# A change to a kernel

A Trainium2 kernel in raw Bass. Each change is traced through the code before it is run; then its result is given, and at the end why.

## The inputs

From the reference program:

~~~python
D_MODEL = 1024
BATCH = 1
SEQ = 1024
DEPTH = 1
N_MIXERS = 2
N_HYENA_LAYERS = (DEPTH + N_MIXERS - 1) // N_MIXERS
N_NA_LAYERS = DEPTH // N_MIXERS
GRID_W = 64
RMS_EPS = 1e-6
HY_SHORT_CONV = 3
HY_EMB_DIM = 33
HY_N_BANDS = (HY_EMB_DIM - 1) // 2
HY_FILTER_WIDTH = 64
HY_FAST_DECAY_PCT = 0.3
HY_SLOW_DECAY_PCT = 1.5
HY_DECAY_TARGET = 1e-2
NA_HEADS = 16
NA_HEAD_DIM = D_MODEL // NA_HEADS
NA_KH = 8
NA_KW = 16
FFN_HIDDEN = -(-8 * D_MODEL // (3 * 256)) * 256
CTX_LEN = 256
GLA_HEADS = 4
GLA_DK = 128
GLA_DV = 256
GLA_KW = GLA_HEADS * GLA_DK
GLA_VW = GLA_HEADS * GLA_DV
GATE_RANK = 16
GATE_NORM = 16.0
CHUNK = 64
ROPE_BASE = 10000.0
POOL_WINDOWS = (2, 4, 8, 16)
POOL_GROUPS = 4
POOL_W = D_MODEL
POOL_GW = POOL_W // POOL_GROUPS
EPS = 1e-6
IN_SPLITS = (GLA_KW, GLA_KW, GLA_VW, GLA_VW, GATE_RANK, GATE_RANK, POOL_W, POOL_W, D_MODEL, D_MODEL)
D_IN = 2 * GLA_KW + 2 * GLA_VW + 2 * GATE_RANK + 2 * POOL_W + 2 * D_MODEL
_drawn_inputs = setup_inputs
def setup_inputs(seed=0):
    out = dict(first_inputs(seed))
    for name, value in second_inputs(seed + 1).items():
        if name != "x":
            out[name + "_2"] = value
    return out
def setup_inputs(seed=0):
    import zlib
    import numpy as np
    out = dict(_drawn_inputs(seed))
    spreads = {}
    factors = {'norm_mix': 2.866,
     'norm_ffn': 10.955,
     'norm_final': 7.892,
     'hy_b_in': 3.208,
     'hy_conv_b': 3.071,
     'hy_f_b1': 8.0,
     'hy_f_b2': 8.0,
     'hy_f_b3': 8.0,
     'hy_f_freq': 8.0,
     'hy_decay': 3.054,
     'b_mod_2': 4.713,
     'hy_b_out': 8.0,
     'ctx_2': 3.375,
     'gla_norm_g_2': 5.334,
     'pool_scale_2': 5.01}
    for name, (base, spread) in spreads.items():
        noise = np.random.default_rng([zlib.crc32(name.encode()), seed]).standard_normal(out[name].shape)
        drawn = base * np.exp(spread * noise) if base else spread * noise
        out[name] = __import__('jax').numpy.asarray(drawn.astype(out[name].dtype))
    for name, factor in factors.items():
        out[name] = (out[name] * factor).astype(out[name].dtype)
    return out
~~~

## The kernel

This version passes the check below. Parts that the changes do not touch are left out, as marked.

~~~python
from contextlib import ExitStack
import numpy as np
import concourse.bass as bass
from concourse import mybir
F32 = mybir.dt.float32
F32R = mybir.dt.float32r
ACT = mybir.ActivationFunctionType
ALU = mybir.AluOpType
ds = bass.ds
P = 128
D = 1024
T = 1024
KT = D // P
# ... lines 14 to 23 left out
N1, N2 = 128, 16
HALF = N1 // 2
GROUPS = 16
# ... lines 27 to 79 left out
        self.eng, self.sem, self.n, self.base = eng, sem, 0, 0
# ... lines 81 to 83 left out
    def wait(self, but=0):
# ... lines 85 to 93 left out
def program(nc, d, out):
    ctx = ExitStack()
    with ctx:
        base = -(-nc.sbuf_base // 64) * 64
        def at(name, shape, offset, dt=F32):
            return nc.alloc_sbuf_tensor_at(name, shape, dt, offset=offset)
        def sem(name):
            return ctx.enter_context(nc.semaphore(name))
# ... lines 102 to 107 left out
        RH = o_wl + 8192
        RA = RH + 65536
        RX = RA + 65536
        RT = RX + 32768
        assert o_small + 568 <= o_raw and RT + 18880 <= nc.sbuf_usable_end
        K = 1024
# ... lines 114 to 128 left out
        X = at("X", [P, KT, T], RX)
        TT = [at(f"T{i}", [P, T], RT + 4 * K * i) for i in range(4)]
        feat = at("feat", [66, T], RA + 32 * K)
        fa = at("fa", [P, T], RA + 36 * K)
        fu = at("fu", [P, T], RA + 40 * K)
        fh = at("fh", [P, T], RA + 44 * K)
# ... lines 135 to 141 stand in the diff
        dec = at("dec", [P, T], RX + 4 * K)
        hb = at("hb", [P, N2, HALF], RX + 8 * K)
        tap = [at(f"tap{u}", [P, T], RX + 12 * K + 4 * K * u) for u in range(2)]
        gsp = [at(f"gsp{u}", [P, T], RX + 20 * K + 4 * K * u) for u in range(2)]
        gacc = at("gacc", [P, T], RX + 28 * K)
        hbs = [at(f"hbs{u}", [P, N1], RT + 16896 + 512 * u) for u in range(2)]
        S = at("S", [P, KT, T], RA)
# ... lines 149 to 154 left out
        sn = [at(f"sn{u}", [P, KT, HALF], RH + 2 * K * u) for u in range(2)]
        st_ = [at(f"st{u}", [HALF, T], RH + 4 * K + 4 * K * u) for u in range(2)]
        sa = [at(f"sa{u}", [P, T], RH + 12 * K + 4 * K * u) for u in range(2)]
        kf = [at(f"kf{u}", [P, 5, P], RX + 2560 * u) for u in range(3)]
        bs = [at(f"bs{u}", [P, T], RX + 8 * K + 4 * K * u) for u in range(2)]
        bg = [at(f"bg{u}", [P, T], RX + 16 * K + 4 * K * u) for u in range(2)]
        ga = [at(f"ga{u}", [P, 512], RX + 24 * K + 2 * K * u) for u in range(2)]
        gb = [at(f"gb{u}", [P, 512], RX + 28 * K + 2 * K * u) for u in range(2)]
# ... lines 163 to 165 left out
        YB = at("YB", [P, N2, T], RH)
# ... lines 167 to 183 left out
        SIN = at("SIN", [P, T], RX)
        V = at("V", [P, NCH, DV], RX + 4 * K)
        VC = at("VC", [P, NCC, DV], RX + 12 * K)
        SR = [at("SRF", [P, NCH, DV], RX + 16 * K), at("SRB", [P, NCH, DV], RX + 24 * K)]
        SCO = TT[0:2]
        OE, SZA, SGA = [KD[0], KD[1]], BB, ROT
# ... lines 190 to 193 left out
        W_U = T + 2 * PAD
# ... lines 195 to 202 left out
        ps = [ctx.enter_context(nc.psum_tensor(f"ps{s}", [P, 2 * 512], F32)) for s in range(4)]
        def dram(name, shape):
            return nc.dram_tensor(name, shape, F32, kind="Internal").ap()
        g1 = dram("g1", [P, N2, T])
        s1 = dram("s1", [P, N2, T])
        xs = dram("xs", [D, T])
# ... lines 209 to 216 left out
        evac = [sem(f"evac{s}") for s in range(4)]
        act_chain, dve_chain = sem("act_chain"), sem("dve_chain")
        ended = {e: sem(f"ended_{e}") for e in ("pe", "act", "dve")}
        def slot(phase, u):
            return (J0[phase] + u) % 4
        def turn(phase, u, i=0, per=0):
            return (J0[phase] + u) // 4 + i * (per // 4)
        def barrier(eng, name, p):
            eng.drain().then_inc(ended[name], 1)
            for other in ("pe", "act", "dve"):
                if other != name:
                    eng.wait_ge(ended[other], p)
# ... lines 229 to 231 left out
        class NormSems:
            def __init__(self, tag, chain=True, split=True, tiles=True):
                self.sq, self.acc, self.r, self.rb = (sem(f"{x}_{tag}") for x in ("sq", "acc", "r", "rb"))
# ... lines 235 to 242 left out
        nf1 = NormSems("fin", chain=False, split=False)
        arg_made, sin_made, hb_zero = sem("arg_made"), sem("sin_made"), sem("hb_zero")
        hbs_made, decay_made, tap_sum = sem("hbs_made"), sem("decay_made"), sem("tap_sum")
        g1_out = [sem("g1_out0"), sem("g1_out1")]
        c_made, s_made = sem("c_made"), sem("s_made")
        sn_made = sem("sn_made")
        s1_out = [sem("s1_out0"), sem("s1_out1")]
        silu_c = sem("silu_c")
        mod_in = [sem(f"mod_in{m}") for m in range(4)]
        mod_used = sem("mod_used")
        spec_in = [sem("spec_in0"), sem("spec_in1")]
# ... lines 254 to 260 stand in the diff
        x_spilled, rot_in, cx_in = sem("x_spilled"), sem("rot_in"), sem("cx_in")
        gate_abs, gate_ln, wup_in = sem("gate_abs"), sem("gate_ln"), sem("wup_in")
        dif_made, exp_made, qk_made = sem("dif_made"), sem("exp_made"), sem("qk_made")
        kdc_made, colexp = sem("kdc_made"), sem("colexp")
# ... lines 265 to 279 left out
        def vcol(name, j=0):
            return vec[:, ds(VEC[name] + j, 1)]
# ... lines 282 to 291 left out
        def evac_at(h, u):
            return h * (HJ // 4) + (turn("heads", u) + 1)
        O_ORDER = (0, 4, 2, 3, 7, 6, 1, 5)
        STATE_JOBS = ((17, 0, range(0, 4)), (18, 1, range(4, NCH)), (19, 0, range(4, NCH - 1)), (20, 1, range(1, 4)))
        def heads_pe(pe, h, free, panel_mm):
            mm = nc.tensor.matmul
# ... lines 298 to 303 left out
            for u in range(2):
                begin(u)
                for c in range(2):
                    last = mm(p(u)[:, c * 512:(c + 1) * 512], wup_h[32 * u:32 * u + 16, :],
# ... lines 308 to 310 left out
            for u in range(2):
                last = mm(p(2)[:, u * 512:u * 512 + TC], wup_h[32 * u:32 * u + 16, :],
# ... lines 313 to 407 left out
        def heads_act(act, h, ch):
# ... lines 409 to 412 left out
            def copied(u, out_, in_, **kw):
                A_(out_, in_, ACT.Copy, **kw).then_inc(evac[slot("heads", u)], 1)
            for u, t in ((0, TT[0]), (1, TT[2])):
                act.wait_ge(aux_done, aux_at(h, u + 1))
                steady(act)
                A_(t[:, :], p(u)[:, :], ACT.Abs, bias=vcol(("b_gf", "b_gb")[u], h)).then_inc(gate_abs, 1)
# ... lines 419 to 494 left out
        def heads_dve(dve, h, ch):
# ... lines 496 to 506 left out
            V_.tensor_scalar(TT[1][:, :], p(0)[:, :], vcol("b_gf", h), 0.0, ALU.add, ALU.min).then_inc(ev(0), 1)
# ... lines 508 to 513 left out
            V_.tensor_scalar(TT[3][:, :], p(1)[:, :], vcol("b_gb", h), 0.0, ALU.add, ALU.min).then_inc(ev(1), 1)
# ... lines 515 to 648 left out
        def _(sp):
            for t, n in ((feat, "feat"), (fw1, "fw1")):
                sp.dma_start(t[:, :], d[n]).then_inc(feat_in, 16)
            def panel(n, s):
                sp.dma_start(wraw[:, s, :, :], d["panels"][ds(n, 1), :, :].rearrange("a p (k m) -> (a p) k m", k=8)
# ... lines 654 to 657 left out
            for k in range(4):
                sp.dma_start(X[:, 2 * k:2 * k + 2, :], xv[:, 2 * k:2 * k + 2, :]).then_inc(x_in[k], 16)
# ... lines 660 to 663 left out
            def panels(lo, hi):
                assert lo >= 2 and (hi - lo) % 2 == 0
                with sp.Fori(0, (hi - lo) // 2) as i:
                    for u in range(2):
                        n = lo + u + i * 2
                        sp.wait_ge(split_made, n - 1)
# ... lines 670 to 675 stand in the diff
                sp.dma_start(t[:, :], d[n]).then_inc(filt_in, 16)
# ... lines 677 to 683 stand in the diff
                    panel(i * 2 + (u + 6), u)
                    for j in range(2):
                        m = 2 * u + j
# ... lines 687 to 720 stand in the diff
            sp.dma_start(CX[:, :, :], d["ctxT"].rearrange("(k p) t -> p k t", p=P)).then_inc(cx_in, 16)
            panels(N0["up2"] + 2, N0["lrx"])
            sp.wait_ge(aux_done, A0["mix"] + 32)
            sp.dma_start(wup_h[:, :], d["wup"][:, 0:DK]).then_inc(wup_in, 16)
# ... lines 725 to 732 left out
            def head_stores(h):
                sp.wait_ge(aux_done, aux_at(h, 3))
                sp.dma_start(wup_h[:, :], d["wup"][:, ds(h * DK + DK, DK)]).then_inc(wup_in, 16)
                for e in range(2):
                    sp.wait_ge(on_made, h * 2 + (e + 1))
                    sp.dma_start(ond[ds(h * 2 + e, 1), :, :].rearrange("k p t -> (k p) t"), OE[e][:, :]
                                 ).then_inc(on_out[e], 16)
            for u in range(HP):
                sp.wait_ge(split_made, n + u - 1)
                panel(n + u, (n + u) % 2)
                if u == 2:
                    sp.wait_ge(nf1.h, KT)
                    sp.dma_start(xsv, X[:, :, :]).then_inc(x_spilled, 16)
# ... lines 746 to 754 left out
            panels(n, n + HP)
# ... lines 756 to 763 left out
            panels(n + 1, NPANELS)
# ... lines 765 to 792 left out
        def _(pe):
            mm = nc.tensor.matmul
# ... lines 795 to 808 left out
start=(q == 0 and w is whi and a == 0), stop=(q == nk - 1 and w is wlo))
# ... lines 810 to 827 left out
            def norm_spread(phase, n, r, width=T):
# ... lines 829 to 832 left out
                last.then_inc(n.rb, 1)
# ... lines 834 to 857 left out
            with pe.Fori(0, 2) as i:
                for q in range(4):
# ... lines 860 to 865 left out
                    for u in range(2):
                        p = begin(1 + u)
                        pe.wait_ge(hbs_made, g * 2 + (u + 1))
                        for c in range(2):
                            last = mm(p[:, c * 512:(c + 1) * 512], hbs[u][:, :], wtap[:, c * 512:(c + 1) * 512],
                                      start=True, stop=True)
                        last.then_inc(aux_done, 1)
                    for u in range(2):
                        p = begin(3 + u)
                        pe.wait_ge(evac[slot("mix", o + 1 + u)], turn("mix", o + 1 + u, i, 20) + 1)
                        for c in range(2):
                            last = mm(p[:, c * 512:(c + 1) * 512], cc("dft_g"), tap[u][:, c * 512:(c + 1) * 512],
                                      start=True, stop=True)
                        last.then_inc(aux_done, 1)
            with pe.Fori(0, N2 // 2) as i:
                for u in range(2):
                    free("sfwd", u, i, 4)
                    pe.wait_ge(sn_made, i * 2 + u + 1)
                    steady(pe)
                    for e in range(KT):
                        last = nc.tensor.transpose(ps[slot("sfwd", u)][0:HALF, e * P:(e + 1) * P], sn[u][:, e, :], ident)
                    last.then_inc(aux_done, 1)
                for u in range(2):
                    free("sfwd", 2 + u, i, 4)
                    pe.wait_ge(evac[slot("sfwd", u)], turn("sfwd", u, i, 4) + 1)
                    for c in range(2):
                        last = mm(ps[slot("sfwd", 2 + u)][:, c * 512:(c + 1) * 512], cc("dft_s", HALF),
                                  st_[u][:, c * 512:(c + 1) * 512], start=True, stop=True)
                    last.then_inc(aux_done, 1)
            free("tapnorm", 0)
            pe.wait_ge(tap_sum, N2)
            for e in range(KT):
# ... lines 898 to 904 stand in the diff
            def inverse(n):
                g, c = n // 2, n % 2
                if n >= 2:
                    pe.wait_ge(spec_ev, n - 1)
                for q, (m, src) in enumerate(((4, ya), (1, yb))):
# ... lines 910 to 932 stand in the diff
                free("inv", e)
                for m in range(N2):
                    last = mm(ps[slot("inv", e)][:, m * HALF:(m + 1) * HALF], YB[:, m, e * P:(e + 1) * P], cc("idft"),
                              start=True, stop=True)
# ... lines 937 to 956 left out
            norm_sums("normf", (TT[2], nf1, KT + 1), (TT[3], n3, KT + 1))
# ... lines 958 to 964 left out
            norm_spread("normf", nf1, nr[:, 0:8])
            free("lrx", 0)
            panel_mm(ps[slot("lrx", 0)], ws, H, T, 8, (n3.lo, 0)).then_inc(panel_done, 1)
            for q in ("lr", "lrx"):
                pe.wait_ge(evac[slot(q, 0)], turn(q, 0) + 1)
# ... lines 970 to 994 left out
        def _(act):
            A_ = nc.scalar.activation
            ch = Steps(act, act_chain)
            def square(n, src, k, ring=TT):
                act.wait_ge(n.acc, k + 1)
                A_(ring[k % 2][:, :], src, ACT.Square).then_inc(n.sq, 1)
# ... lines 1001 to 1004 left out
            def norm_hi(n, hi, shift=None, ring=TT):
                for k in range(KT):
                    act.wait_ge(n.h, k + 1)
                    if shift is None:
                        A_(hi(k), ring[k % 2][:, :], ACT.Copy).then_inc(n.hi, 1)
# ... lines 1010 to 1013 left out
            def gained_hi(n, src, dst, gain):
                A_(dst, src, ACT.Copy, scale=gain).then_inc(n.hi, 1)
            act.wait_ge(vec_in, 16)
            for k in range(KT):
                act.wait_ge(x_in[k // 2], 16)
                gained_hi(n1, X[:, k, :], H[:, 0, k, :], vcol("norm_mix", k))
                square(n1, X[:, k, :], k)
# ... lines 1021 to 1026 left out
            def middle(slot_, count, n, t, f):
                act.wait_ge(evac[slot_], count)
                steady(act)
                A_(t[:, :], zp[:, 1:T + 1], ACT.Identity, scale=vcol("cw1", f), bias=vcol("cb", f)).then_inc(c_made, 1)
            def first_z(phase, n, f):
                middle(slot(phase, 0), turn(phase, 0) + 1, n, (ca, cb_)[n % 2], f)
            sine(0)
            act.wait_ge(n1.rb, 1)
            A_(R1[:, :], ps[slot("norm1", 0)][:, :], ACT.Copy).then_inc(evac[slot("norm1", 0)], 1)
            act.wait_ge(filt_in, 80)
            ch.link(A_(dec[:, :], dec[:, :], ACT.Abs))
            for u in range(2):
                act.sem_inc(g1_out[u], 16)
# ... lines 1040 to 1045 left out
            A_(crep[:, :], crep[:, :], ACT.Silu).then_inc(silu_c, 1)
            first_z("zin2", 2, 9)
            first_z("zin3", 3, 17)
            with act.Fori(0, 3) as i:
                for u in range(4):
                    middle(slot("zin4", u), turn("zin4", u, i, 4) + 1, i * 4 + u, (ca, cb_)[u % 2],
                           i * 2 + (10 + 8 * (u % 2) + u // 2))
            def decays(n2, u):
                for r in (0, HALF):
                    i_ = A_(hbs[u][r:r + HALF, r:r + HALF], hb[r:r + HALF, ds(n2, 1), :].rearrange("p a b -> p (a b)"),
                            ACT.Copy)
                i_.then_inc(hbs_made, 1)
                A_(tap[u][:, :], dec[:, :], ACT.Exp, scale=cst[:, ds(n2 + CST["tneg"], 1)],
# ... lines 1059 to 1071 stand in the diff
                        act.wait_ge(g1_out[u], g * 16 + 16)
                        A_(gsp[u][:, :], ps[s][:, :], ACT.Copy).then_inc(evac[s], 1)
                        act.wait_ge(evac[s], turn("mix", o + 3 + u, i, 20) + 1)
                        act.dma_start(g1[:, ds(g * 2 + u, 1), :], gsp[u][:, :].unsqueeze(1)).then_inc(g1_out[u], 16)
                        if q not in tail:
                            act.wait_ge(tap_sum, g * 2 + (u + 1))
                            steady(act)
# ... lines 1079 to 1103 stand in the diff
                if n >= 2:
                    act.wait_ge(yb_in[c], 16 * (n // 2))
                A_(yi[c][:, :], ps[2 * c + 1][:, 512:1024], ACT.Copy).then_inc(spec_ev, 1)
                act.wait_ge(spec_ev, n + 1)
                act.dma_start(YB[8 * (n // 2):8 * (n // 2) + 8, :, 512 * c:512 * c + 512], yi[c][:, :]
                              ).then_inc(yb_in[c], 16)
            for n in range(2 * GROUPS):
# ... lines 1111 to 1113 left out
                act.wait_ge(spec_gm, 2 * n + 1)
                A_(ga[c][:, :], ps[2 * c][:, 512:1024], ACT.Copy).then_inc(spec_g, 1)
                act.wait_ge(spec_gm, 2 * n + 2)
                A_(gb[c][:, :], ps[2 * c + 1][:, 0:512], ACT.Copy).then_inc(spec_g, 1)
# ... lines 1118 to 1124 stand in the diff
            for e in range(KT):
                if e >= 2:
                    act.wait_ge(evac[slot("inv", e - 2)], turn("inv", e - 2) + 1)
                A_(TT[e % 2][:, :], S[:, e, :], ACT.Copy, scale=vcol("skip", e)).then_inc(skip_made, 1)
# ... lines 1129 to 1131 left out
            def residual_squares(ph, n, src, gain=None):
                with act.Fori(0, 2) as i:
                    for u in range(4):
                        e = i * 4 + u
                        x = src[:, ds(e, 1), :].rearrange("p a t -> p (a t)")
                        act.wait_ge(evac[slot(ph, u)], turn(ph, u, i, 4) + 1)
                        steady(act)
                        if gain is not None:
                            gained_hi(n, x, H[:, 0, ds(e, 1), :].rearrange("p a t -> p (a t)"), vcol(gain, e))
# ... lines 1141 to 1143 left out
            residual_squares("wout", n2, X, "norm_ffn")
            rsqrt(n2)
            act.wait_ge(n2.rb, 1)
            A_(TT[3][:, :], ps[slot("norm2", 0)][:, :], ACT.Copy).then_inc(evac[slot("norm2", 0)], 1)
            def ff_act(f, t, g, gturn):
# ... lines 1149 to 1153 left out
                A_(A[:, 0, ds(t, 1), :].rearrange("p a t -> p (a t)"), TT[2][:, :], ACT.Copy).then_inc(ff_hi, 1)
            ff_act(0, 0, slot("first", 0), turn("first", 0))
            ff_act(1, 1, slot("second", 1), turn("second", 1))
            f0 = 0
            for p, nf in enumerate(FPARTS):
# ... lines 1159 to 1163 left out
                for q, (ph, trips) in enumerate(UPS[p]):
                    t0 = 2 * q if p else 2
                    with act.Fori(0, trips) as i:
                        for u in range(2):
                            g = slot(ph, 2 * u)
                            ff_act(i * 2 + (f0 + t0 + u), i * 2 + (t0 + u), g, turn(ph, 2 * u, i, 4))
# ... lines 1170 to 1175 left out
            with act.Fori(0, 2) as i:
                for u in range(4):
                    e = i * 4 + u
                    act.wait_ge(evac[slot("down2", u)], turn("down2", u, i, 4) + 1)
                    act.wait_ge(nf1.acc, e + 1)
                    steady(act)
                    x = X[:, ds(e, 1), :].rearrange("p a t -> p (a t)")
                    A_(TT[0][:, :], x, ACT.Square).then_inc(nf1.sq, 1)
                    act.wait_ge(n3.acc, e + 1)
# ... lines 1185 to 1190 stand in the diff
            act.wait_ge(panel_done, N0["lrx"] + 1)
            A_(LRT[0:48, 0:T], ps[slot("lrx", 0)][0:48, :], ACT.Copy).then_inc(evac[slot("lrx", 0)], 1)
            for u in range(2):
                act.sem_inc(on_out[u], 16)
# ... lines 1195 to 1199 left out
            for q, t in enumerate(O_ORDER):
                if q == 2:
                    act.wait_ge(on_made, 2 * HEADS)
                if t >= KT - 2:
                    src = OE[t % 2]
                else:
                    src = TT[q % 4 if q < 4 else q - 6]
# ... lines 1207 to 1209 left out
                A_(A[:, 0, t, :], src[:, :], ACT.Copy).then_inc(za_hi, 1)
# ... lines 1211 to 1214 left out
                if q == 3:
                    for u in range(2):
                        act.wait_ge(ga_out[u], 16 * (HEADS + 1))
                    for k in range(4):
                        act.dma_start(X[:, 2 * k:2 * k + 2, :], gad[2 * k:2 * k + 2, :, :].rearrange("k p t -> p k t")
                                      ).then_inc(ga_in, 16)
            with act.Fori(0, 2) as i:
                for u in range(4):
                    e = i * 4 + u
                    act.wait_ge(ma_made, e + 1)
                    act.dma_start(mad[ds(e, 1), :, :].rearrange("k p t -> (k p) t"),
                                  X[:, ds(e, 1), :].rearrange("p a t -> p (a t)")).then_inc(ma_out, 16)
            act.wait_ge(pool_pad, 1)
            for g in range(4):
# ... lines 1229 to 1232 left out
                for u in range(2):
                    s = slot("pool", 6 * g + u)
                    act.wait_ge(panel_done, N0["pool"] + 4 * g + u + 1)
                    A_(up[u][:, PAD:PAD + T], ps[s][:, :], ACT.Copy).then_inc(evac[s], 1)
# ... lines 1237 to 1240 left out
                for m in range(2):
                    act.wait_ge(evac[slot("pool", 6 * g + 4 + m)], turn("pool", 6 * g + 4 + m) + 1)
                    A_(A[:, 0, 2 * g + m, :], TT[2 + m][:, :], ACT.Copy).then_inc(pb_hi, 1)
# ... lines 1244 to 1250 left out
            def ma_load(e, u):
                act.dma_start(TT[2 + u][:, :], mad[ds(e, 1), :, :].rearrange("k p t -> (k p) t")).then_inc(ma_in[u], 16)
            def merged_hi(e, u):
                act.wait_ge(mb_made, e + 1)
                steady(act)
                A_(H[:, 0, ds(e, 1), :].rearrange("p a t -> p (a t)"), TT[u][:, :], ACT.Copy).then_inc(m_hi, 1)
# ... lines 1257 to 1275 left out
        def _(dve):
# ... lines 1277 to 1291 left out
            def norm_rstd(n, phase, v, r, q):
                w = v.shape[1]
                dve.wait_ge(aux_done, A0[phase] + 1)
                V_.tensor_scalar(v, ps[slot(phase, 0)][:, 0:w], 1.0 / D, EPS, ALU.mult, ALU.add).then_inc(n.var, 1)
                newton(n, v, r, q)
            def norm_tiles(n, phase, src, gain, hi=None, lo=None, shift=None, ring=TT, width=T):
                r = ps[slot(phase, 0)][:, 0:width]
                def low(k):
                    dve.wait_ge(n.hi, k + 1)
                    t = ring[k % 2][:, :]
                    if shift is None:
                        i_ = V_.tensor_tensor(lo(k), t, hi(k).bitcast(F32), ALU.subtract)
                    else:
                        i_ = V_.scalar_tensor_tensor(out=lo(k), in0=t, scalar=shift(k), in1=hi(k).bitcast(F32),
                                                     op0=ALU.add, op1=ALU.subtract)
                    i_.then_inc(n.lo, 1)
                dve.wait_ge(n.rb, 1)
                for k in range(KT):
                    if k >= 2 and hi is not None:
                        dve.wait_ge(n.lo, k - 1)
                    V_.scalar_tensor_tensor(out=src(k) if hi is None else ring[k % 2][:, :], in0=src(k),
                                            scalar=gain(k), in1=r, op0=ALU.mult, op1=ALU.mult).then_inc(n.h, 1)
                    if k and hi is not None:
                        low(k - 1)
                dve.wait_ge(n.h, KT)
                dve.sem_inc(evac[slot(phase, 0)], 1)
                if hi is not None:
                    low(KT - 1)
# ... lines 1320 to 1323 left out
            def x_tile(k):
                return X[:, k, :]
            def argument(l):
# ... lines 1327 to 1333 left out
                dve.wait_ge(evac[s], turn(phase, u) + 1)
# ... lines 1335 to 1363 left out
            dve.wait_ge(evac[slot("norm1", 0)], turn("norm1", 0) + 1)
# ... lines 1365 to 1375 left out
            def s_conv(n, e, h):
                t = (ca, cb_)[h]
                conv(n, e + (8 + 8 * h), t[:, :], t[:, :])
                if h:
                    V_.tensor_tensor(S[:, ds(e, 1), :].rearrange("p a t -> p (a t)"), ca[:, :], cb_[:, :],
                                     ALU.mult).then_inc(s_made, 1)
                    dve.wait_ge(s_made, e + 1)
# ... lines 1383 to 1389 left out
            with dve.Fori(0, 3) as i:
                ch.enter(i, 8 + 8 + 1)
                for u in range(4):
                    z_tile(slot("zin4", u), turn("zin4", u, i, 4) + 1, i * 4 + (N0["zin4"] + u),
                           i * 2 + (10 + 8 * (u % 2) + u // 2))
                    for j in range(2):
                        m = 2 * u + j
                        dve.wait_ge(mod_in[m % 4], i * 32 + 16 * (m // 4 + 1))
                        for w in range(2):
                            i_ = V_.tensor_tensor_reduce(mprod[:, :], mw[m % 4][:, :], crep[:, w * D:(w + 1) * D], 1.0, 0.0,
                                                         ALU.mult, ALU.add, macc[:, m, w:w + 1])
                            if w:
                                i_.then_inc(mod_used, 1)
                                dve.wait_ge(mod_used, i * 8 + (m + 1))
# ... lines 1404 to 1407 left out
                ch.link(V_.tensor_tensor(mod[:, ds(i * 8, 8), :], macc[:, :, :],
                                         vec[:, ds(i * 8 + VEC["b_mod"], 8)].unsqueeze(2).to_broadcast([P, 8, 2]), ALU.add))
# ... lines 1410 to 1414 left out
            with dve.Fori(0, 2) as i:
                ch.enter(i, 16)
                for q in range(4):
                    o, g = 5 * q, i * 4 + q
                    z_tile(slot("mix", o), turn("mix", o, i, 20) + 1, g + N0["mix"], g)
# ... lines 1420 to 1424 left out
                    for u in range(2):
                        s = slot("mix", o + 1 + u)
                        dve.wait_ge(evac[s], turn("mix", o + 1 + u, i, 20) + 1)
                        ch.link(V_.scalar_tensor_tensor(out=tabs[:, :], in0=tap[u][:, :], scalar=-1.0, in1=tap[u][:, :],
                                                        op0=ALU.mult, op1=ALU.max))
                        V_.tensor_tensor(gacc[:, :], tabs[:, :], gacc[:, :], ALU.add).then_inc(tap_sum, 1)
                        dve.wait_ge(tap_sum, g * 2 + (u + 1))
                    conv(g + N0["mix"], g, ca[:, :], G0[:, ds(g, 1), :].rearrange("p a t -> p (a t)"))
                ch.leave(2, 16)
            with dve.Fori(0, N2 // 2) as i:
                for u in range(2):
                    s = slot("sfwd", 2 + u)
                    dve.wait_ge(aux_done, i * 4 + (A0["sfwd"] + 3 + u))
                    dve.wait_ge(s1_out[u], i * 16 + 16)
                    V_.tensor_copy(sa[u][:, :], ps[s][:, :]).then_inc(evac[s], 1)
            for u in range(2):
                dve.wait_ge(s1_out[u], 16 * (N2 // 2 + 1))
# ... lines 1442 to 1448 stand in the diff
                if n >= 2:
                    dve.wait_ge(spec_inv, n - 1)
# ... lines 1451 to 1457 stand in the diff
                                 ).then_inc(y_lo, 1)
            for e in range(KT):
                s, y = slot("inv", e), TT[2 + e % 2]
                dve.wait_ge(skip_made, e + 1)
# ... lines 1462 to 1464 left out
                V_.scalar_tensor_tensor(out=y[:, :].rearrange("p (a b) -> p a b", b=N2),
                                        in0=ps[s][:, :].rearrange("p (b a) -> p a b", a=HALF),
                                        scalar=rn[:, e:e + 1], in1=TT[e % 2][:, :].rearrange("p (a b) -> p a b", b=N2),
                                        op0=ALU.mult, op1=ALU.add).then_inc(evac[s], 1)
                dve.wait_ge(evac[s], turn("inv", e) + 1)
# ... lines 1470 to 1476 left out
            with dve.Fori(0, 2) as i:
                for u in range(4):
                    e = i * 4 + u
                    dve.wait_ge(panel_done, e + (N0["wout"] + 1))
                    x = X[:, ds(e, 1), :].rearrange("p a t -> p (a t)")
                    V_.scalar_tensor_tensor(out=x, in0=ps[slot("wout", u)][:, :], scalar=vcol("b_out", e), in1=x,
                                            op0=ALU.add, op1=ALU.add).then_inc(evac[slot("wout", u)], 1)
                    dve.wait_ge(evac[slot("wout", u)], turn("wout", u, i, 4) + 1)
                    gained_lo(n2, e, x, H[:, 1, ds(e, 1), :].rearrange("p a t -> p (a t)"),
                              H[:, 0, ds(e, 1), :].rearrange("p a t -> p (a t)"), vcol("norm_ffn", e))
                    add_square(n2, e, TT[2][:, :], TT[u % 2][:, :])
            norm_rstd(n2, "norm2", nv[:, 0:8], nr[:, 0:8], nq[:, 0:8])
            dve.wait_ge(evac[slot("norm2", 0)], turn("norm2", 0) + 1)
            def ff_dve(f, t, pg, pu, gs, gturn, us, uturn):
# ... lines 1491 to 1498 left out
                V_.tensor_tensor(A[:, 1, ds(t, 1), :].rearrange("p a t -> p (a t)"), TT[2][:, :],
                                 A[:, 0, ds(t, 1), :].rearrange("p a t -> p (a t)").bitcast(F32),
                                 ALU.subtract).then_inc(ff_lo, 1)
                dve.wait_ge(ff_lo, f + 1)
            def jobs2(a, u, b, v):
                return (N0[a] + u + 1, N0[b] + v + 1, slot(a, u), turn(a, u), slot(b, v), turn(b, v))
            ff_dve(0, 0, *jobs2("first", 0, "second", 0))
            ff_dve(1, 1, *jobs2("second", 1, "second", 2))
            ch.link(V_.tensor_tensor(gfm[:, :], mgs[:, :, 0], vec[:, VEC["norm_final"]:VEC["norm_final"] + 8], ALU.mult))
            f0 = 0
            for p, nf in enumerate(FPARTS):
# ... lines 1510 to 1514 left out
                for q, (ph, trips) in enumerate(UPS[p]):
                    t0 = 2 * q if p else 2
                    with dve.Fori(0, trips) as i:
                        for u in range(2):
                            g, v = 2 * u, 2 * u + 1
                            ff_dve(i * 2 + (f0 + t0 + u), i * 2 + (t0 + u), i * 4 + (N0[ph] + g + 1),
                                   i * 4 + (N0[ph] + v + 1), slot(ph, g), turn(ph, g, i, 4), slot(ph, v),
                                   turn(ph, v, i, 4))
                    if last:
# ... lines 1524 to 1526 left out
                        else:
                            norm_tiles(ncx, "normcb", lambda k: CX[:, k, :], lambda k: mgs[:, k, 1:2],
# ... lines 1529 to 1532 left out
                if last:
                    dve.wait_ge(ncx.h, KT)
                    sum_start(nf1, TT[2][:, :], 1)
                    sum_start(n3, TT[3][:, :], 1)
                with dve.Fori(0, 2) as i:
                    for u in range(4):
                        e = i * 4 + u
                        dve.wait_ge(panel_done, e + (N0[ph] + 1))
                        x = X[:, ds(e, 1), :].rearrange("p a t -> p (a t)")
                        V_.tensor_tensor(x, ps[slot(ph, u)][:, :], x, ALU.add).then_inc(evac[slot(ph, u)], 1)
                        dve.wait_ge(evac[slot(ph, u)], turn(ph, u, i, 4) + 1)
                        if last:
                            add_square(nf1, e, TT[2][:, :], TT[0][:, :], 1)
                            add_square(n3, e, TT[3][:, :], TT[1][:, :], 1)
            sl = slot("normf", 0)
            dve.wait_ge(aux_done, A0["normf"] + 1)
            ch.link(V_.tensor_scalar(nv[:, 0:8], ps[sl][:, 0:8], 1.0 / D, EPS, ALU.mult, ALU.add))
            ch.link(V_.tensor_scalar(nv[:, 8:16], ps[sl][:, 8:16], 1.0 / D, None, ALU.mult))
            V_.scalar_tensor_tensor(out=nv[:, 8:16], in0=nv[:, 0:8], scalar=EPS, in1=nv[:, 8:16],
                                    op0=ALU.mult, op1=ALU.add).then_inc(n3.var, 1)
            newton(n3, nv[:, :], nr[:, :], nq[:, :])
# ... lines 1554 to 1560 stand in the diff
                heads_dve(dve, h, ch)
                ch.leave(HEADS, HEAD_STEPS)
            for u in range(2):
                dve.wait_ge(ga_out[u], 16 * (HEADS + 1))
            for q, t in enumerate(O_ORDER):
                src = OE[t % 2] if t >= KT - 2 else TT[q % 4 if q < 4 else q - 6]
                dve.wait_ge(za_hi, q + 1)
                V_.tensor_tensor(A[:, 1, t, :], src[:, :], A[:, 0, t, :].bitcast(F32), ALU.subtract).then_inc(za_lo, 1)
            dve.wait_ge(ga_in, 64)
            with dve.Fori(0, 2) as i:
                for u in range(4):
                    e, s = i * 4 + u, slot("mixa", u)
                    x = X[:, ds(e, 1), :].rearrange("p a t -> p (a t)")
                    dve.wait_ge(panel_done, e + (N0["mixa"] + 1))
                    V_.tensor_tensor(x, x, ps[s][:, :], ALU.mult).then_inc(evac[s], 1)
                    dve.wait_ge(evac[s], turn("mixa", u, i, 4) + 1)
# ... lines 1577 to 1583 left out
            for g, w in enumerate(POOL_WINDOWS):
                dve.wait_ge(pool_in, 32 * (g + 1))
                for u in range(2):
                    s = slot("pool", 6 * g + u)
                    dve.wait_ge(evac[s], turn("pool", 6 * g + u) + 1)
                    src, span, width, q = up[u], 1, W_U, 0
                    while span < w:
                        width -= span
                        dst = (wa, wb)[q % 2]
                        ch.link(V_.tensor_tensor(dst[:, 0:width], src[:, 0:width], src[:, span:span + width], ALU.add))
                        src, span, q = dst, span * 2, q + 1
                    lo = PAD - w // 2
                    ch.link(V_.tensor_tensor(pd[u][:, :], src[:, lo:lo + T], icnt[:, :], ALU.mult))
                    V_.tensor_tensor(pd[u][:, :], pd[u][:, :], up[u][:, PAD:PAD + T], ALU.subtract).then_inc(pd_made, 1)
                    dve.wait_ge(pd_made, 2 * g + u + 1)
                for m in range(2):
                    s = slot("pool", 6 * g + 4 + m)
                    dve.wait_ge(aux_done, A0["pool"] + 2 * g + m + 1)
                    dve.wait_ge(evac[slot("pool", 6 * g + 2 + m)], turn("pool", 6 * g + 2 + m) + 1)
                    V_.scalar_tensor_tensor(out=TT[2 + m][:, :], in0=ps[s][:, :], scalar=vcol("pool_scale", 2 * g + m),
# ... lines 1604 to 1608 left out
            with dve.Fori(0, KT // 4) as i:
                for u in range(4):
# ... lines 1611 to 1614 left out
                    dve.wait_ge(evac[s], turn("mixb", u, i, 4) + 1)
# ... lines 1616 to 1635 left out
def _constants():
# ... lines 1637 to 1670 left out
    kf = np.zeros((GROUPS, P, 5, P))
# ... lines 1672 to 1788 left out
~~~

## The check

Each version is built for the chip and then run in the instruction-level simulator with its race detector on. The run must end, and the outputs must be finite and agree with the reference within bounds. A version can fail by a data race, a semaphore race, a deadlock, NaN or inf, wrong values, a read of memory that it has not written, or a refusal by the build. The simulator fills memory that was never written with NaN and refuses most reads of bytes that still belong to an earlier tile.

## Change 1, to the kernel above

~~~diff
--- before.py
+++ after.py
@@ -135,7 +135,7 @@
         fw1 = at("fw1", [66, P], RA + 8 * K)
         fw2 = at("fw2", [P, P], RA + 8 * K + 512)
         fw3 = at("fw3", [P, P], RA + 9 * K)
-        crep = at("crep", [P, 2 * D], RX + 12 * K)
+        crep = at("crep", [P, 2 * D], RX + 20 * K)
         mw = [at(f"mw{m}", [P, D], RA + 48 * K + 4 * K * m) for m in range(4)]
         mprod = at("mprod", [P, D], RX + 28 * K)
         wtap = at("wtap", [P, T], RX)
@@ -254,7 +254,7 @@
         spec_gm, spec_xm, spec_g, spec_y, spec_inv, spec_ev = (
             sem(f"spec_{x}") for x in ("gm", "xm", "g", "y", "inv", "ev"))
         yb_in = [sem("yb_in0"), sem("yb_in1")]
-        kf_in = [sem(f"kf_in{u}") for u in range(3)]
+        kg_in = [sem(f"kg_in{u}") for u in range(3)]
         skip_made, y_made, y_hi, y_lo = sem("skip_made"), sem("y_made"), sem("y_hi"), sem("y_lo")
         xr_in = sem("xr_in")
         sg_made, ff_prod, ff_hi, ff_lo = (sem(x) for x in ("sg_made", "ff_prod", "ff_hi", "ff_lo"))
@@ -670,6 +670,7 @@
                         panel(n, (lo + u) % 2)
             def modp(f, m):
                 sp.dma_start(mw[m][:, :], d["modp"][ds(f, 1), :, :].rearrange("a p k -> (a p) k")).then_inc(mod_in[m], 16)
+            panels(2, 4)
             sp.wait_ge(n1.lo, KT)
             sp.wait_ge(n1.acc, KT + 2)
             for t, n in ((wtap, "wtap"), (dec, "dec")):
@@ -677,7 +678,7 @@
             sp.dma_start(crep[:, :], d["cvec"].to_broadcast([P, 2 * D])).then_inc(filt_in, 16)
             for m in range(4):
                 modp(m, m)
-            panels(2, 6)
+            panels(4, 6)
             with sp.Fori(0, 5) as i:
                 for u in range(2):
                     sp.wait_ge(split_made, i * 2 + (u + 5))
@@ -687,34 +688,34 @@
                         sp.wait_ge(mod_used, i * 4 + (m + 1))
                         modp(i * 4 + (m + 4), m)
             panels(16, 24)
+            g1r = g1.rearrange("p n t -> (p n) t")
+            s1r = s1.rearrange("p n t -> (p n) t")
+            def filter_load(g):
+                if g >= 3:
+                    sp.wait_ge(spec_inv, 2 * g - 4)
+                sp.dma_start(bg[g % 2][:, :], g1r[g * P:(g + 1) * P, :]).then_inc(kg_in[g % 3], 16)
+                sp.dma_start(kf[g % 3][:, :, :].rearrange("p a m -> p (a m)"), d["kfft"][g, :, :]).then_inc(kg_in[g % 3], 16)
+            for u in range(2):
+                sp.wait_ge(g1_out[u], 16 * (N2 // 2 + 1))
+            sp.wait_ge(tap_sum, N2)
+            filter_load(0)
+            filter_load(1)
             with sp.Fori(0, N2 // 2) as i:
                 for u in range(2):
                     s = slot("sfwd", 2 + u)
                     sp.wait_ge(evac[s], turn("sfwd", 2 + u, i, 4) + 1)
                     sp.dma_start(s1[:, ds(i * 2 + u, 1), :], sa[u][:, :].unsqueeze(1)).then_inc(s1_out[u], 16)
             for u in range(2):
-                sp.wait_ge(g1_out[u], 16 * (N2 // 2 + 1))
                 sp.wait_ge(s1_out[u], 16 * (N2 // 2 + 1))
-            sp.wait_ge(ended["pe"], 1)
-            sp.wait_ge(ended["act"], 1)
-            g1r = g1.rearrange("p n t -> (p n) t")
-            s1r = s1.rearrange("p n t -> (p n) t")
-            def spec_load(g):
-                u = g % 2
-                for t, src in ((bg[u][:, :], g1r[g * P:(g + 1) * P, :]), (bs[u][:, :], s1r[g * P:(g + 1) * P, :])):
-                    sp.dma_start(t, src).then_inc(spec_in[u], 16)
-            def kfft_load(g):
-                sp.dma_start(kf[g % 3][:, :, :].rearrange("p a m -> p (a m)"), d["kfft"][g, :, :]).then_inc(kf_in[g % 3], 16)
             for g in range(GROUPS):
                 if g >= 2:
                     sp.wait_ge(spec_xm, 2 * g - 2)
-                spec_load(g)
-                if g >= 3:
-                    sp.wait_ge(spec_inv, 2 * g - 4)
-                kfft_load(g)
-            sp.wait_ge(ended["pe"], 2)
-            sp.wait_ge(ended["act"], 2)
-            sp.wait_ge(ended["dve"], 2)
+                sp.dma_start(bs[g % 2][:, :], s1r[g * P:(g + 1) * P, :]).then_inc(spec_in[g % 2], 16)
+                if g >= 2:
+                    filter_load(g)
+            sp.wait_ge(ended["pe"], 1)
+            sp.wait_ge(ended["act"], 1)
+            sp.wait_ge(ended["dve"], 1)
             sp.dma_start(X[:, :, :], xv).then_inc(xr_in, 16)
             panels(24, N0["up2"] + 2)
             sp.wait_ge(panel_done, N0["up2"])
@@ -898,7 +899,9 @@
                 last = mm(ps[slot("tapnorm", 0)][:, e:e + 1], gacc[:, e * P:(e + 1) * P], ones[:, 0:1],
                           start=True, stop=True)
             last.then_inc(aux_done, 1)
-            barrier(pe, "pe", 1)
+            for u in range(N2 * 2 - 3, N2 * 2):
+                pe.wait_ge(evac[slot("sfwd", u)], turn("sfwd", u) + 1)
+            pe.wait_ge(evac[slot("tapnorm", 0)], turn("tapnorm", 0) + 1)
             def bank(c, b):
                 s = 2 * c + b // 2
                 return ps[s][:, (b % 2) * 512:(b % 2) * 512 + 512]
@@ -910,23 +913,29 @@
                     pe.wait_ge(spec_y, 2 * n + q + 1)
                     last = mm(bank(c, 3), kf[g % 3][:, m, :], src[c][:, :], start=(q == 0), stop=(q == 1))
                 last.then_inc(spec_inv, 1)
-            for n in range(2 * GROUPS):
+            def filter_spectra(n):
                 g, c = n // 2, n % 2
-                u = g % 2
                 if c == 0:
-                    pe.wait_ge(spec_in[u], 32 * (g // 2 + 1))
-                    pe.wait_ge(kf_in[g % 3], 16 * (g // 3 + 1))
+                    pe.wait_ge(kg_in[g % 3], 32 * (g // 3 + 1))
                 if n >= 2:
                     pe.wait_ge(spec_g, 2 * n - 2)
                 for m, b in ((2, 1), (3, 2)):
-                    mm(bank(c, b), kf[g % 3][:, m, :], bg[u][:, c * 512:(c + 1) * 512], start=True, stop=True
+                    mm(bank(c, b), kf[g % 3][:, m, :], bg[g % 2][:, c * 512:(c + 1) * 512], start=True, stop=True
                        ).then_inc(spec_gm, 1)
-                mm(bank(c, 0), kf[g % 3][:, 0, :], bs[u][:, c * 512:(c + 1) * 512], start=True, stop=True
+            filter_spectra(0)
+            filter_spectra(1)
+            for n in range(2 * GROUPS):
+                g, c = n // 2, n % 2
+                if n >= 2:
+                    filter_spectra(n)
+                if c == 0:
+                    pe.wait_ge(spec_in[g % 2], 16 * (g // 2 + 1))
+                mm(bank(c, 0), kf[g % 3][:, 0, :], bs[g % 2][:, c * 512:(c + 1) * 512], start=True, stop=True
                    ).then_inc(spec_xm, 1)
                 if n:
                     inverse(n - 1)
             inverse(2 * GROUPS - 1)
-            barrier(pe, "pe", 2)
+            barrier(pe, "pe", 1)
             for u in range(2):
                 pe.wait_ge(yb_in[u], 16 * GROUPS)
             for e in range(KT):
@@ -1059,13 +1068,21 @@
                    bias=cst[:, ds(n2 + CST["tmask"], 1)]).then_inc(decay_made, 1)
             act.wait_ge(const_in, 16)
             act.wait_ge(hb_zero, 1)
-            act.wait_ge(mod_used, 24)
             for u in range(2):
                 decays(u, u)
+            act.wait_ge(mod_used, 24)
+            Sv = S[:, :, :].rearrange("p k (a b) -> p k a b", b=N2)
+            def gather(n, u):
+                A_(sn[u][:, :, :], Sv[:, :, :, ds(n, 1)].rearrange("p k a b -> p k (a b)"), ACT.Copy
+                   ).then_inc(sn_made, 1)
             def mixed(i, steps, tail):
                 for q in steps:
                     o, g = 5 * q, i * 4 + q
                     middle(slot("mix", o), turn("mix", o, i, 20) + 1, g, ca, g)
+                    if q in tail:
+                        act.wait_ge(s_made, KT)
+                        gather(0, 0)
+                        gather(1, 1)
                     for u in range(2):
                         s = slot("mix", o + 3 + u)
                         act.wait_ge(aux_done, i * 16 + (A0["mix"] + 4 * q + 3 + u))
@@ -1079,25 +1096,15 @@
                             decays(g * 2 + (u + 2), u)
             mixed(0, range(4), ())
             mixed(1, range(4), (3,))
-            for u in range(2):
-                act.wait_ge(g1_out[u], 16 * (N2 // 2 + 1))
-            act.wait_ge(s_made, KT)
-            Sv = S[:, :, :].rearrange("p k (a b) -> p k a b", b=N2)
-            def gather(n, u):
-                A_(sn[u][:, :, :], Sv[:, :, :, ds(n, 1)].rearrange("p k a b -> p k (a b)"), ACT.Copy
-                   ).then_inc(sn_made, 1)
             def transposed(i):
                 for u in range(2):
                     act.wait_ge(aux_done, i * 4 + (A0["sfwd"] + 1 + u))
                     A_(st_[u][:, :], ps[slot("sfwd", u)][0:HALF, :], ACT.Copy).then_inc(evac[slot("sfwd", u)], 1)
-            gather(0, 0)
-            gather(1, 1)
             with act.Fori(0, N2 // 2 - 1) as i:
                 transposed(i)
                 for u in range(2):
                     gather(i * 2 + u + 2, u)
             transposed(N2 // 2 - 1)
-            barrier(act, "act", 1)
             def spec_inverse(n):
                 c = n % 2
                 act.wait_ge(spec_inv, n + 1)
@@ -1118,7 +1125,7 @@
                 if n:
                     spec_inverse(n - 1)
             spec_inverse(2 * GROUPS - 1)
-            barrier(act, "act", 2)
+            barrier(act, "act", 1)
             def y_hi_of(e):
                 act.wait_ge(y_made, e + 1)
                 A_(A[:, 0, e, :], TT[2 + e % 2][:, :], ACT.Copy).then_inc(y_hi, 1)
@@ -1185,6 +1192,8 @@
                     steady(act)
                     A_(TT[1][:, :], x, ACT.Square, scale=vcol("norm_final", e)).then_inc(n3.sq, 1)
             rsqrt(n3, 16)
+            act.wait_ge(nf1.rb, 1)
+            A_(TT[3][:, :], ps[slot("normf", 0)][:, :], ACT.Copy).then_inc(evac[slot("normf", 0)], 1)
             norm_hi(n3, h_hi, lambda k: mod[:, k, 0:1])
             act.wait_ge(aux_done, A0["lr"] + 1)
             A_(LRT[0:48, T:T + TC], ps[slot("lr", 0)][0:48, 0:TC], ACT.Copy).then_inc(evac[slot("lr", 0)], 1)
@@ -1442,7 +1451,6 @@
             s = slot("tapnorm", 0)
             dve.wait_ge(aux_done, A0["tapnorm"] + 1)
             V_.reciprocal(rn[:, :], ps[s][:, 0:8]).then_inc(evac[s], 1)
-            barrier(dve, "dve", 1)
             for n in range(2 * GROUPS):
                 c = n % 2
                 dve.wait_ge(spec_xm, n + 1)
@@ -1451,7 +1459,7 @@
                 for q, (t, gg) in enumerate(((ya, ga), (yb, gb))):
                     dve.wait_ge(spec_g, 2 * n + q + 1)
                     V_.tensor_tensor(t[c][:, :], ps[2 * c][:, 0:512], gg[c][:, :], ALU.mult).then_inc(spec_y, 1)
-            barrier(dve, "dve", 2)
+            barrier(dve, "dve", 1)
             def y_lo_of(e):
                 dve.wait_ge(y_hi, e + 1)
                 V_.tensor_tensor(A[:, 1, e, :], TT[2 + e % 2][:, :], A[:, 0, e, :].bitcast(F32), ALU.subtract
@@ -1554,7 +1562,11 @@
             dve.wait_ge(n3.r, 1)
             dve.sem_inc(nf1.r, 1)
             norm_tiles(n3, "norm3", x_tile, lambda k: gfm[:, k:k + 1], h_hi, h_lo, lambda k: mod[:, k, 0:1])
-            norm_tiles(nf1, "normf", x_tile, lambda k: vcol("norm_final", k))
+            dve.wait_ge(evac[slot("normf", 0)], turn("normf", 0) + 1)
+            for k in range(KT):
+                V_.scalar_tensor_tensor(out=X[:, k, :], in0=X[:, k, :], scalar=vcol("norm_final", k), in1=TT[3][:, :],
+                                        op0=ALU.mult, op1=ALU.mult).then_inc(nf1.h, 1)
+            dve.wait_ge(nf1.h, KT)
             dve.wait_ge(rot_in, 32)
             with dve.Fori(0, HEADS) as h:
                 ch.enter(h, HEAD_STEPS)
~~~

### Trace

1. Hunks in order.
- `crep` moves from RX+12K to RX+20K (8 KiB).
- `kf_in` becomes `kg_in`.
- SP: `panels(2, 4)` is hoisted above the `n1` waits, leaving `panels(4, 6)`.
- SP: the filter loads (`bg`, `kf`) of groups 0 and 1 are issued before the s1 stores, `bs` loads stay after them, and the `ended` waits go from 1 and 2 to 1.
- PE: barrier 1 becomes four `evac` waits; `filter_spectra(0)` and `(1)` are hoisted; barrier 2 becomes 1.
- ACT: `decays` moves above the `mod_used` wait; the first two gathers move into `mixed`; `g1_out` waits and barrier 1 go.
- ACT and DVE: the normf spread is copied to `TT[3]`, and DVE multiplies from there.
- DVE: barrier 1 goes.

2. RX map in KiB: `wtap` 0–4, `dec` 4–8, `hb` 8–12, `tap` 12–20, `gsp` 20–28, `gacc`/`mprod` 28–32. Of these, new `crep` at 20–28 lies on `gsp` only. Is `gsp` written while DVE still reads `crep`? ACT passes `act.wait_ge(mod_used, 24)` before `mixed`; three trips of eight increments give exactly 24, each on the second reduce (`if w`). Closed. The early `decays` writes `tap` at 12–20, which `crep` has left; the old X is dead there because `filt_in` 80 covers loads issued after `n1.lo` and `n1.acc`. `hb_zero` and `const_in` still stand before it.

3. `panels(2, 4)`: one trip, n=2 waits `split_made` 1, n=3 waits 2. Could split 1 depend on something SP issues later? The split code and PE's opening are left out. In the printed lines `feat`, `fw1` and the X loads are issued earlier, and the two `n1` waits concern ACT/DVE work on X. No cycle shows. Panel order and raw-slot parity are unchanged: 2 and 3 go to slots 0 and 1, and 4 starts at slot 0.

4. Gathers inside `mixed(1, …, (3,))`: at q=3, g=7, `sn` is written at RH 0–4K, over H. Has PE finished H? `middle(slot("mix", 15), …)` waits the `evac` of the last z panel, which DVE makes from that panel's PSUM result. Matmuls complete in program order, as the Trainium skill's TensorE page states, so earlier H reads are over too. `s_made` reaches 8: e=1 from zin2/zin3, six more from zin4's twelve tiles, the first from left-out lines, as the same wait previously needed. All precede the mix loop on DVE, so this wait cannot block on the mix. `tap_sum` is not needed between.

5. Filter loads. SP waits `g1_out[u] >= 16 * 9`: one seed of 16 plus eight stores per u. It waits `tap_sum >= 16`: two per g, eight g. `bg[0]` at 16–20 covers `tap[1]`; `bg[1]` at 20–24 covers `gsp[0]`; `kf[0..1]` at 0–5 KiB covers `wtap` and part of `dec`. The last `tap` read by PE precedes the ACT copy into `gsp`, whose store is counted in `g1_out`; DVE's abs reads precede `tap_sum`; `wtap` reads are earlier PE matmuls; `dec` reads precede the last taps. g1 in DRAM is complete. All four overlaps are ordered.

6. Reuse. `filter_load(2)` has no `spec_inv` wait, but follows `spec_xm >= 2`: xm of n=0 and 1 comes after both their `bg[0]` matmuls in PE order. `kf[2]` at 5–7.5 KiB is fresh, over dead `dec`. For g=3: `spec_xm >= 4` frees `bg[1]` (n=2,3), `spec_inv >= 2` frees `kf[0]` (n=0,1). For g=15: `spec_xm >= 28` covers group 13, `spec_inv >= 26` covers group 12. Semaphores: two DMAs add 32 to `kg_in[g%3]`, PE waits `32 * (g // 3 + 1)`. The next pair on that semaphore is issued after `spec_inv`, hence after PE's wait, so no partial mixing of the kind the DMA page warns of. `spec_in` gets 16 per group against `16 * (g // 2 + 1)`, and g+2 follows PE's consumption.

7. Deadlock by the new SP order? The filter loads of groups 0 and 1 precede the s1 stores, but need only ACT's mix stores and DVE's sums. PE's sfwd needs no filters; DVE's first `sa` write waits `s1_out` 16, the seed counted in the total of nine. So the mix finishes, SP proceeds to the stores, then `bs`. PE's hoisted spectra come after tapnorm and wait only for `kg_in`, already issued. No cycle.

8. PSUM without barrier 1. sfwd has 32 jobs, tapnorm is next. PE waits evac for 29, 30, 31 and tapnorm; tapnorm shares job 28's slot, so all four slots are empty before `filter_spectra(0)` writes `ps[0]`, `ps[1]` and `(1)` writes `ps[2]`, `ps[3]`. `turn("sfwd", 29)` equals the looped turn at i=7, u=1. Later `filter_spectra(n)` waits `spec_g >= 2n-2`. ACT's bank 1 and DVE's bank 0 reads are distinct banks.

9. SBUF without barrier 1. `ga` at 24–28 covers `gsp[1]`: ACT writes after `spec_gm`, which follows `kg_in`, which follows `g1_out`. `gb` at 28–32 covers `gacc`: PE's tapnorm reads finished before PE's evac wait. `bs` at 8–16 covers `hb` and `tap[0]`, ordered by step 5. `YB` covers `sn`, `st_`, `sa`: its DMA follows `spec_ev`, hence `spec_xm`, hence the `bs` loads after the final `s1_out`. Addresses of `ya`, `yb`, `yi` are left out; their writers run after PE, ACT and SP chains above.

10. Barrier numbers: all three engines and SP now use 1 consistently; a further barrier in unprinted lines cannot be read here.

11. normf. Is `TT[3]` free when ACT copies? It was the n3 sum read by PE's `norm_sums("normf", …)`, earlier in PE order than the spread that raises `nf1.rb`. `norm_hi` uses only `TT[0:2]`. Does `nf1.rb` wait on ACT work below the copy? The spread's `nf1.r` comes from DVE after `newton`, fed by `rsqrt(n3, 16)` above. Lines 958–964 of PE are left out; the visible lrx panel, needing `n3.lo`, comes after the normf spread. So no printed cycle.

12. DVE waits `evac` turn+1, then computes X·gain·r as before. Both tensors are SBUF from partition 0, and `nf1.h` gets 8 for SP's spill. One `evac` increment replaces one. `LRT` is an input of later heads, which overwrite `TT[3]`, so they do not share bytes. The heads' first `TT[3]` write is DVE, after `nf1.h`.

13. No fault found. The riskiest access is `bg`/`kf` landing on `tap`, `gsp`, `wtap` and `dec` while sfwd runs; `sp.wait_ge(g1_out[u], 16 * (N2 // 2 + 1))` with `sp.wait_ge(tap_sum, N2)` closes it. Remaining doubt lies in left-out lines: the split's dependencies and PE's order before normf. The forecast is that it passes.

Verdict before the run: it passes the check (chance of passing: 85 in 100).

### Result

The version passed the check.

## Why change 1 passed

A near version failed with a data race:

~~~text
RaceCondition: Single-core race (core 0)
WRITE(bg0_111) without proper synchronization with prior op READ(tap1_87) which is DVE instruction #301, but this WRITE is only synchronized with DVE instructions through #298. The current op is SDMA packets on HWDGE queue of SP (qSPDynamicHW) engines 0,1,2,3,4,5,6,7,8,9,10,11,12,13,14,15 (#61 on engine 0).
[cut]
~~~

From that version to this one:

~~~diff
--- before.py
+++ after.py
@@ -698,4 +698,5 @@
             for u in range(2):
                 sp.wait_ge(g1_out[u], 16 * (N2 // 2 + 1))
+            sp.wait_ge(tap_sum, N2)
             filter_load(0)
             filter_load(1)
~~~

`bg[0]` sits at RX+16K, the same bytes as `tap[1]`. `filter_load(0)` now fills it by DMA before the s1 stores, while DVE may still be taking the last absolute value from `tap[1]`.

The `g1_out` waits do not cover that read. They show that ACT's g1 copies, and the PE products that read the taps, are finished. ACT's own `act.wait_ge(tap_sum, g * 2 + (u + 1))` stands after the g1 store of the same `u`, and in the last mix step, where q=3 is in `tail`, it is skipped as well. No printed wait on DVE's read of `tap[1]` therefore precedes the last g1 store, which can land while DVE lags.

`sp.wait_ge(tap_sum, N2)` closes this. The second DVE operation of each tap increments `tap_sum` and consumes the chained result of the `tap` read, so 16 means that all sixteen reads are over.

The near version differs by that line alone. Its message names the pair: `WRITE(bg0_111)` on SP's queue against `READ(tap1_87)`, DVE #301, with DVE ordered only through #298. The deciding rule comes from the code and the message: a `g1_out` count carries no order with DVE's last reads.

In the passing kernel before the change, SP waited `ended["pe"]` at 1, and PE reached that barrier only after `pe.wait_ge(tap_sum, N2)`. The simulator pass settles nothing about the chip.

The trace in hindsight. The forecast was right. Step 5 decided it: it set `bg[0]` on `tap[1]` and closed the DVE read with `tap_sum`, the line whose absence fails the near version; step 13 named it again. Step 5 did not state why `g1_out` alone falls short, namely that ACT issues the last g1 store without first waiting for DVE's read of `tap[1]`.

Left-out lines bore on step 3 (split code), step 4 (where H lies and the zin2/zin3 tiles), step 7 (the `s1_out` seed), step 9 (`ya`, `yb`, `yi`), step 10 (further barriers) and step 11 (PE before the spread). Step 12's claim on `LRT` was inferred from use. The pass settles these doubts for the checker's run only.

To carry over. When a load is hoisted above a barrier onto reused bytes, list every engine that still reads those bytes and find a wait for each; a completed store of a derived result does not cover another engine's separate read of the source if the store was issued without first waiting for that read.
